# A change to a kernel

A Trainium2 kernel in raw Bass. Each change is traced through the code before it is run; then its result is given, and at the end why.

## The inputs

From the reference program:

~~~python
D_MODEL = 1024
BATCH = 1
SEQ = 512
DEPTH = 1
DEC_BATCH = 8
DEC_SEQ = 1
PAST_LEN = 2048
PAGE_SIZE = 128
HEAD_DIM = D_MODEL // 16
NSA_HEADS = 8
NSA_KV_HEADS = 2
NSA_GROUP = NSA_HEADS // NSA_KV_HEADS
MLSTM_HEADS = 4
POOL_GROUPS = 4
NSA_W = NSA_HEADS * HEAD_DIM
KV_W = NSA_KV_HEADS * HEAD_DIM
MLSTM_W = MLSTM_HEADS * HEAD_DIM
POOL_W = POOL_GROUPS * HEAD_DIM
MIX_W = NSA_W + MLSTM_W + POOL_W
IN_SPLITS = (NSA_W, 6 * KV_W, 3 * NSA_HEADS, 3 * MLSTM_W, 2 * MLSTM_HEADS, MLSTM_W, POOL_W)
IN_W = NSA_W + 6 * KV_W + 3 * NSA_HEADS + 3 * MLSTM_W + 2 * MLSTM_HEADS + MLSTM_W + POOL_W
CMP_STRIDE = 16
CMP_LEN = 2 * CMP_STRIDE
SLC_BLOCK = 64
SLC_RATIO = SLC_BLOCK // CMP_STRIDE
N_SEL = 16
WINDOW = 512
Q_BLOCK = 128
MLSTM_CHUNK = 64
POOL_WINDOWS = (2, 4, 8, 16)
POOL_STATE = 15
D_FF = 2816
FFN_CONV = 3
RMS_EPS = 1e-6
NEG = -1e30
FORCE = 1e6
kernel_name = 'hybrid_nsa_mlstm_pool_decoder_step'
~~~

The reference program's inputs, by name, type and shape:

~~~text
x_prompt: float32 [1, 512, 1024]
x_sample: float32 [8, 1, 1024]
cache_k: float32 [1, 160, 128, 2, 2, 64]
cache_v: float32 [1, 160, 128, 2, 2, 64]
cache_win_k: float32 [1, 8, 512, 2, 64]
cache_win_v: float32 [1, 8, 512, 2, 64]
state_mlstm_C: float32 [1, 8, 4, 64, 64]
state_mlstm_n: float32 [1, 8, 4, 64]
state_mlstm_m: float32 [1, 8, 4]
state_pool: float32 [1, 8, 15, 256]
state_ffn_conv: float32 [1, 8, 2, 5632]
page_table: int32 [8, 16]
c_prompt: float32 [1, 1024]
c_sample: float32 [8, 1024]
norm1_g: float32 [1, 1024]
norm2_g: float32 [1, 1024]
ada_w: float32 [1, 1024, 6144]
ada_b: float32 [1, 6144]
w_in: float32 [1, 1024, 2592]
nsa_cmp_pos: float32 [1, 2, 32, 64]
nsa_cmp_w: float32 [1, 2, 64, 64]
nsa_cmp_b: float32 [1, 2, 64]
mlstm_gate_b: float32 [1, 8]
pool_w: float32 [1, 4, 64, 64]
pool_scale: float32 [1, 256]
w_out: float32 [1, 1024, 1024]
ffn_w_up: float32 [1, 1024, 5632]
ffn_conv_w: float32 [1, 3, 5632]
ffn_conv_b: float32 [1, 5632]
ffn_w_down: float32 [1, 2816, 1024]
final_g: float32 [1024]
~~~

## The kernel

This version passes the check below. Parts that the changes do not touch are left out, as marked.

~~~python
from contextlib import ExitStack
import numpy as np
import concourse.bass as bass
from concourse import mybir
F32 = mybir.dt.float32
F32R = mybir.dt.float32r
I32 = mybir.dt.int32
ALU = mybir.AluOpType
ACT = mybir.ActivationFunctionType
AX = mybir.AxisListType.X
P = 128
D = 1024
KD = D // P
S = 512
NB = 8
T = S + NB
# ... lines 17 to 19 left out
NH = 8
PAGE = 128
NPG = 16
NPHYS = 160
HALF = NPG // 2
NCB = 127
NCP = S // 16 - 1
# ... lines 27 to 30 left out
SCALE = HD ** -0.5
# ... lines 32 to 43 left out
def _layout(parts):
    at, out = 0, {}
# ... lines 46 to 49 left out
PAR, NPAR = _layout([("g1", 8), ("g2", 8), ("gf", 8), ("ada_b", 48), ("conv_w", 132), ("conv_b", 44), ("pool_s", 2),
                     ("wpos", 64), ("bk", 1), ("gate_b", 1), ("igb", 1), ("fgb", 1), ("c", 72),
                     ("cw", 256), ("bv", 128), ("pw", 256), ("mn", 64), ("mm", 1)])
CON, NCON = _layout([("ident", 128), ("ones", 128), ("mean", 128), ("cq", 128), ("ct", 128), ("cadd", 124), ("cmul", 124),
# ... lines 54 to 67 left out
ITEMS = PART1 + PART2 + LATE
# ... lines 69 to 73 left out
def places():
    out = []
    for g in range(NSLOT):
        turn = (g - N_A) % (RAW + EXTRA)
        if g < EARLY:
            out.append(("early", g))
        elif g >= NMAIN:
            out.append(("early", g - NMAIN))
        elif N_A <= g < len(PART1) and turn >= RAW:
            out.append(("extra", turn - RAW))
        elif N_A <= g < len(PART1):
            out.append(("raw", (N_A + turn) % RAW))
        else:
            out.append(("raw", g % RAW))
    return out
TOKEN_ITEMS = [n for n, (kind, t, _) in enumerate(PART1) if kind == "in" and t >= N_FM]
PLACE = places()
BEFORE = [max((o for o in range(g) if PLACE[o] == PLACE[g]), default=None) for g in range(NSLOT)]
def events(first, last):
    soft = {9: "slc_exp", 18: "flip"}
    out, pend = [], []
    for n in range(first, last):
        kind, t, _ = PART1[n]
        out.append(("lin", n))
        out += pend
# ... lines 99 to 110 stand in the diff
            out += pend
            pend = []
    return out + pend
EVENTS_A, EVENTS_B = events(0, N_A), events(N_A, len(PART1))
def trunk_kernel(nc, xT, wst, par_d, con_d, hot_d, ltri_d, pt_d, cacheA, cacheV, winK, winV, mC, mst, plst, ffst,
                 o_y, o_fm, o_vn, o_st, o_snv, o_wk, o_wv, o_C, o_m, o_pool, o_sC, o_sn, o_sm, o_spool, o_ffp, o_ffs):
    with ExitStack() as ctx:
        def sb(name, shape, dt=F32):
            return ctx.enter_context(nc.sbuf_tensor(name, shape, dt))
        def sem(name):
            return ctx.enter_context(nc.semaphore(name))
        base = -(-nc.sbuf_base // 32) * 32
        arena = sb("arena", [P, 30210])
        def at(name, col, shape, dt=F32):
            return nc.alloc_sbuf_tensor_at(name, shape, dt, offset=base + 4 * col)
        mix = arena[:, 0:4160].rearrange("p (k n) -> p k n", k=KD)
        hR = at("hR", 4160, [P, 2, KD, T], F32R)
        fR = at("fR", 12480, [P, 2, FH, T], F32R)
        big = arena[:, 12480:27464]
        pT = big[:, 0:17 * T].rearrange("p (t n) -> p t n", t=17)
        pages = big[:, 17 * T:17 * T + 2 * HALF * 384].rearrange("p (s j n) -> p s j n", s=2, j=HALF)
        early = [v[:, g * D:(g + 1) * D] for v in (big, arena[:, 4160:12480]) for g in range(EARLY // 2)]
        extra = [arena[:, 4160 + at:4160 + at + D] for at in (1024, 2048, 6144)]
# ... lines 134 to 150 left out
        qs = sb("qs", [P, NB, NH])
        sall_all = sb("sall", [P, NPG * P + NB])
        sall = sall_all[0:64, :]
        scm = sb("scm", [64, P])
        vc = sb("vc", [P, NB, P])
        ptt = sb("ptt", [1, NB * NPG], I32)
        def lay(at, parts):
            out = []
            for n in parts:
# ... lines 160 to 166 stand in the diff
        sn, gN, cout, smr, cst = lay(27464, [1152, 96, 260, 214, 1024])
        gN = gN.rearrange("p (i n) -> p i n", i=ST)
        cout = cout.rearrange("p (h n) -> p h n", h=4)
        tmpv = cst
        KEEP = 4160
        ctmp, kN, wj, dt_, wk, hN, r36, mro, hot = lay(KEEP, [1024, 1024, 1280, 1024, 256, 1024, 512, 512, HOT])
        mrow = arena[:, KEEP + 7168:KEEP + 8192].rearrange("p (a n) -> p a n", a=2)
        kN = kN.rearrange("p (t i n) -> p t i n", t=2, i=ST)
        dt_ = dt_.rearrange("p (a n) -> p a n", a=2)
        wj = (wj, arena[:, 0:1280])
        wk = [v.rearrange("p (j n) -> p j n", j=ST) for v in (wk, arena[:, 1280:1536])]
        hN = hN.rearrange("p (i n) -> p i n", i=ST)
        lfo, zro, bro = sq[:, 0, 0:S], sq[:, 1, 0:S], rstd[:, 0:S]
        pr, prT = lay(KEEP, [2048, 2048])
        md, pc = arena[:, KEEP + 5120:KEEP + 6144], arena[:, KEEP + 7168:KEEP + 7168 + 32 * NCP]
        mds = arena[:, KEEP + 8192:KEEP + 8208]
# ... lines 183 to 187 left out
        zp = (arena[:, KEEP + 3072:KEEP + 3072 + 15 + S], arena[:, 1400:1400 + 15 + S])
# ... lines 189 to 202 left out
        lateT = arena[:, 2264:2264 + D]
        kct = sb("kct", [P, P])
        pcT = sb("pcT", [P, 2, P])
        vcp = sb("vcp", [P, P])
        pooled = sb("pooled", [P, 2, P])
# ... lines 208 to 215 left out
        zsum = sb("zsum", [P, 2, NB])
        mout = sb("mout", [4, 2])
        mv = sb("mv", [P, 32])
        qc = sb("qc", [P, 16])
# ... lines 220 to 225 stand in the diff
        ssx = sb("ssx", [64, 16])
        ps = ctx.enter_context(nc.psum_tensor("ps", [P, 8, 512], F32))
        def con_(name, a=0, b=None, rows=P):
            at, n = CON[name]
            return con[0:rows, at + a:at + (n if b is None else b)]
        def par_(name, a=0, b=None, lo=0, hi=P):
            at, n = PAR[name]
            return par[lo:hi, at + a:at + (n if b is None else b)]
        ident = con_("ident")
# ... lines 235 to 249 left out
        cache_landed = [sem(f"cache_landed{i}") for i in range(2)]
        vcache_landed = [sem(f"vcache_landed{i}") for i in range(2)]
        win_landed, vwin_landed = sem("win_landed"), [sem(f"vwin_landed{i}") for i in range(2)]
        vmul_ready, vmul_used = sem("vmul_ready"), sem("vmul_used")
# ... lines 254 to 260 left out
        silu_exp, silu_ready = sem("silu_exp"), sem("silu_ready")
        xn_ready, h_sample = sem("xn_ready"), sem("h_sample")
        evac_act, evac_dve = sem("evac_act"), sem("evac_dve")
        qs_ready = sem("qs_ready")
        slc_scored, slc_evac = sem("slc_scored"), sem("slc_evac")
# ... lines 266 to 271 stand in the diff
                                                        sem("rt_evac"))
        act_step = sem("act_step")
        bc_evac = sem("bc_evac")
        bc_done, mscore_done, dmask_done, dt_done, w_done = (sem("bc_done"), sem("mscore_done"), sem("dmask_done"),
# ... lines 276 to 302 left out
        def raw_slot(g):
            kind, i = PLACE[g]
            return raw[:, i] if kind == "raw" else (early if kind == "early" else extra)[i].rearrange("p (k n) -> p k n", k=KD)
        def landed(g):
            kind, i = PLACE[g]
# ... lines 308 to 310 left out
        def raw_wait(eng, g):
            kind, i = PLACE[g]
            shared = EARLY_GROUP.count(EARLY_GROUP[i]) if kind == "early" else 1
            eng.wait_ge(landed(g), 16 * shared * PLACE[:g + 1].count(PLACE[g]))
# ... lines 315 to 321 left out
        OFF = [0, 512, 896, 1152]
        block = ctx.enter_context(nc.Block())
        @block.sync
        def _(sp):
# ... lines 326 to 336 left out
            def load_half(i):
                b, s = i // 2, i % 2
                if i >= 2:
                    sp.wait_ge(comp_done, i - 1)
                    sp.wait_ge(slc_scored, i - 1)
                for j, pg in enumerate(page_numbers(i)):
                    sp.dma_start(pages[:, s, j, :], cacheA[bass.ds(pg, 1), :, :].rearrange("a p n -> (a p) n"))\
                      .then_inc(cache_landed[s], 16)
# ... lines 345 to 356 left out
            sp.wait_ge(comp_done, 2 * NB)
# ... lines 358 to 448 left out
        def _(pool):
            G = nc.gpsimd
            pool.dma_start(ptt[:, :], pt_d).then_inc(table_landed, 16)
            nc.gpsimd.memset(qs[:, :, :], 0.0).then_inc(memset_done, 1)
            nc.gpsimd.memset(vm[:, :, :, HD:HD + 1], 1.0).then_inc(memset_done, 1)
# ... lines 454 to 466 stand in the diff
                ins.then_inc(pool_step, 1)
                pool.wait_ge(pool_step, chain[0])
            def pool_heads():
# ... lines 470 to 512 left out
        def _(pe):
            mm = nc.tensor.matmul
            def norm_sum(k):
                pe.wait_ge(sq_ready, k + 1)
                mm(ps[:, 4, 0:TH], con_("mean"), sq[:, k % 2, 0:TH], start=(k == 0), stop=(k == KD - 1))
                mm(ps[:, 5, 0:TH], con_("mean"), sq[:, k % 2, TH:T], start=(k == 0), stop=(k == KD - 1)).then_inc(sq_used, 1)
            def norm_total(n):
                pe.wait_ge(sum_ready, n * (KD - 1))
                mm(ps[:, 4, 0:TH], con_("mean"), rstd[:, 0:TH], start=True, stop=True)
                mm(ps[:, 5, 0:TH], con_("mean"), rstd[:, TH:T], start=True, stop=True).then_inc(total_done, 1)
            PASSES = [(0, 0), (0, 1), (1, 0)]
            def product(n):
                kind, t, chunks = ITEMS[n]
                a = 2 * (n % 2)
                if kind == "ada":
                    raw_wait(pe, n)
                    for k in range(KD):
                        last = mm(ps[strips[k % 4], a, 0:P], sc[:, k, :], raw_slot(n)[:, k, :], start=(k < 4), stop=(k >= 4))
                    last.then_inc(slot_done, 1)
                    return
                for j in range(chunks):
# ... lines 534 to 537 left out
                    if (kind, t) in (("in", 0), ("out", 0), ("up", 0)):
                        v = ("in", "out", "up").index(kind)
                        pe.wait_ge(h_hi, v * KD + j + 1)
                        pe.wait_ge(h_lo, v * KD + j + 1)
                    if kind in ("down0", "down1") and t == 0:
                        pe.wait_ge(f_lo, FH * (kind == "down1") + j + 1)
                    src = fR if kind[:4] == "down" else hR
                    for q, (wp, hp) in enumerate(PASSES):
                        for half in range(2):
                            last = mm(ps[:, a + half, 0:TH], wR[:, i % 2, wp, k, :], src[:, hp, j, half * TH:(half + 1) * TH],
                                      start=(j == 0 and q == 0), stop=(j == chunks - 1 and q == 2))
                    if k == KD - 1:
                        last.then_inc(slot_done, 1)
                    elif j == chunks - 1:
# ... lines 552 to 557 stand in the diff
            count = {"slc": 0, "turn": 0}
            def step(ev):
                if ev[0] == "lin":
                    n = ev[1]
# ... lines 562 to 571 left out
                elif ev[0] == "turn":
                    n = ev[1]
                    pe.wait_ge(evac_act, n + 1)
                    if count["turn"] >= 2:
                        pe.wait_ge(turn_evac, count["turn"] - 1)
                    mm(ps[:, 2 * (n % 2) + 1, 0:9], turned(n, count["turn"]), fold[:, 0:9], start=True, stop=True).then_inc(turn_done, 1)
                    count["turn"] += 1
                elif ev[0] == "tokens":
                    n = ev[1]
                    pe.wait_ge(evac_act, n + 1)
                    v = sq[:, n % 2, :]
                    for i in range(ST):
                        nc.tensor.transpose(ps[:, 2 * (n % 2), i * P:(i + 1) * P], v[:, i * P:(i + 1) * P], ident)
                    nc.tensor.transpose(ps[0:NB, 2 * (n % 2) + 1, 0:P], v[:, S:T], ident).then_inc(tokens_done, 1)
                elif ev[0] == "slc":
# ... lines 587 to 599 stand in the diff
                    for c in range(NPG):
                        nc.tensor.transpose(ps[:, 4 + c // 8, (c % 8) * 64:(c % 8 + 1) * 64], sall[:, c * P:(c + 1) * P],
                                            ident[0:64, 0:64])
                    for c in range(ST):
                        nc.tensor.transpose(ps[:, 6, c * 64:(c + 1) * 64], swin[0:64, c * P:(c + 1) * P], ident[0:64, 0:64])
                    nc.tensor.transpose(ps[0:NCB, 7, 0:64], scm[:, 0:NCB], ident[0:64, 0:64])
                    nc.tensor.transpose(ps[0:NB, 7, 64:128], sall[:, NPG * P:NPG * P + NB], ident[0:64, 0:64])
                    nc.tensor.transpose(ps[0:NB, 7, 128:192], swin[0:64, S:S + NB], ident[0:64, 0:64]).then_inc(spT_done, 1)
                elif ev[0] == "blocks":
                    b = ev[1]
# ... lines 610 to 624 stand in the diff
            pe.wait_ge(tokens_evac, len(TOKEN_ITEMS))
            pe.wait_ge(turn_evac, 16)
            pe.wait_ge(blocks_evac, NB)
            pe.wait_ge(cmp_evac, NB)
            pe.wait_ge(slc_evac, NE)
            for t in range(2):
                for i in range(ST):
                    last = nc.tensor.transpose(ps[:, 4 + t, i * P:(i + 1) * P], pT[:, T_MK + t, i * P:(i + 1) * P], ident)
            last.then_inc(kn_T, 1)
            for c, t in enumerate([T_MQ, T_MQ + 1, T_MK, T_MK + 1, T_G]):
                last = nc.tensor.transpose(ps[0:NB, c // 4, (c % 4) * P:(c % 4 + 1) * P], sT[:, t, :], ident)
            last.then_inc(sn_T, 1)
            for i in range(ST):
                last = nc.tensor.transpose(ps[:, 3, i * P:(i + 1) * P], pT[:, T_G, i * P:(i + 1) * P], ident)
            last.then_inc(g_T, 1)
            pe.wait_ge(pooled_ready, NB + 1)
            mm(ps[:, 6, 0:NCP], par_("cw", 0, P), pooled[:, 0, 0:NCP], start=True, stop=True)
            mm(ps[0:NCP, 6, P:2 * P], pooled[:, 1, 0:NCP], par_("cw", P, 2 * P), start=True, stop=False)
            mm(ps[0:NCP, 6, P:2 * P], con_("ones", 0, NCP, 1), par_("bv", hi=1), start=False, stop=True).then_inc(blocks_done, 1)
# ... lines 644 to 652 left out
            pe.wait_ge(blocks_evac, NB + 1)
            for c in range(4 * ST):
# ... lines 655 to 657 left out
                at = (c % 8) * 2 * NCP
                last = mm(ps[:, r // 2, at:at + 2 * NCP], pT[:, r, i * P:(i + 1) * P], kct[:, 64:64 + 2 * NCP],
# ... lines 660 to 663 left out
            for i in range(ST):
                last = nc.tensor.transpose(ps[:, 5, i * 36:(i + 1) * 36], r36[0:36, i * P:(i + 1) * P], ident[0:36, 0:36])
# ... lines 666 to 668 left out
            pe.wait_ge(blocks_evac, NB + 1)
            pe.wait_ge(hot_landed, 16)
            mm(ps[0:64, 6, 384:384 + NB], qs[:, :, :], sT[:, T_KS, :], start=True, stop=True)
            mm(ps[0:64, 6, 384 + NB:384 + 2 * NB], qs[:, :, :], sT[:, T_KW, :], start=True, stop=True).then_inc(snew_done, 1)
# ... lines 673 to 678 stand in the diff
                    pe.wait_ge(w_done, 4 * hh + 4)
                    if hh:
                        pe.wait_ge(num_evac, hh)
                for i in ((0, 1), (2,), (3,), ())[part]:
                    for j in range(i + 1):
                        at = OFF[j] + (i - j) * P
                        mm(ps[:, 6, i * 65:i * 65 + 65], wj[hh % 2][:, at:at + P], vm[:, j, hh, :], start=(j == 0), stop=(j == i))
                if part == 3:
                    for j in range(ST):
                        last = mm(ps[0:HD, 3, hh * 65:hh * 65 + 65], wk[hh % 2][:, j, :], vm[:, j, hh, :], start=(j == 0),
# ... lines 689 to 692 left out
            for q in range(21):
                if q < 16:
# ... lines 695 to 698 left out
                    mm(ps[:, 4 + q % 2, 0:S - j * P], pT[rows, T_MK + t, j * P:(j + 1) * P], pT[rows, T_MQ + t, j * P:S],
# ... lines 700 to 702 left out
                if q == 14:
                    pe.wait_ge(imp_in, 1)
                    pe.wait_ge(bc_evac, 4)
                    mm(ps[0:64, 7, 0:NCB], con_("grp", rows=64), scm[:, 0:NCB], start=True, stop=True).then_inc(imp_done, 1)
# ... lines 707 to 733 left out
            def flip(u):
# ... lines 735 to 745 left out
                nc.tensor.transpose(ps[0:NCP, 6, 0:P], pc[:, u, 0:NCP], ident).then_inc(t_done, 1)
            def values(u):
# ... lines 748 to 760 left out
                mm(out, vcp[0:NCP, rows], pcT[0:NCP, u % 2, :], start=False, stop=True).then_inc(pv_done, 1)
# ... lines 762 to 808 left out
        def _(act):
            A = nc.scalar.activation
            chain = [0]
            def link(ins):
                chain[0] += 1
                ins.then_inc(act_step, 1)
                act.wait_ge(act_step, chain[0])
# ... lines 816 to 823 left out
            def hi(i):
# ... lines 825 to 828 left out
                A(wR[:, i % 2, 0, :, :], raw[:, g % RAW, :, :], ACT.Identity).then_inc(hi_ready, 1)
            def normed(n, shift):
                act.wait_ge(h_sample, n + 1)
                A(hR[:, 0, :, S:T], sc2[:, :, 0:NB], ACT.Identity).then_inc(hs_hi, 1)
                for k in range(KD):
                    act.wait_ge(xn_ready, n * KD + k + 1)
# ... lines 835 to 840 stand in the diff
            act.wait_ge(var_ready, 1)
            A(rstd[:, :], rstd[:, :], ACT.Sqrt).then_inc(root_ready, 1)
            count = {"slc": 0, "ada": 0, "turn": 0}
            def step(ev):
                if ev[0] == "turn":
                    act.wait_ge(turn_done, count["turn"] + 1)
                    t = PART1[ev[1]][1]
                    A(mod[:, t, :], ps[:, 2 * (ev[1] % 2) + 1, 0:9], ACT.Identity, bias=par_("ada_b", t, t + 1)).then_inc(turn_evac, 1)
                    count["turn"] += 1
# ... lines 850 to 854 left out
                if ev[0] == "lin":
                    n = ev[1]
                    kind, t, _ = PART1[n]
                    if kind == "in" and n < SPLIT[-1] and SPLIT.index(n) + 1 < N_IN:
                        hi(SPLIT.index(n) + 1)
                    item_ready(act, n)
                    if kind == "ada":
                        if n >= N_A and n in BEFORE:
                            load_weights(BEFORE.index(n))
                        if count["ada"] >= 2:
                            act.wait_ge(turn_done, count["ada"] - 1)
                        A(turned(n, count["ada"]), ps[:, 2 * (n % 2), 0:P], ACT.Identity).then_inc(evac_act, 1)
# ... lines 867 to 870 left out
                    if t < N_FM:
                        A(sT[:, t, :], two[:, 1, TH - NB:TH], ACT.Identity, scale=scale)
                        A(pT[:, t, :].rearrange("p (a n) -> p a n", a=2), two, ACT.Identity, scale=scale).then_inc(evac_act, 1)
                    else:
                        if TOKEN_ITEMS.index(n) >= 2:
                            act.wait_ge(tokens_done, TOKEN_ITEMS.index(n) - 1)
                        A(sq[:, n % 2, :].rearrange("p (a n) -> p a n", a=2), two, ACT.Identity).then_inc(evac_act, 1)
                    if t == 3:
                        act.wait_ge(evac_act, n + 1)
                        act.wait_ge(memset_done, 2)
                        for hh in range(NH):
                            rows = hr[hh // G]
                            last = A(qs[rows, :, hh], sT[rows, hh % G, :], ACT.Identity)
                        last.then_inc(qs_ready, 1)
                elif ev[0] == "tokens":
                    n = ev[1]
# ... lines 887 to 889 left out
                    A(sn[0:NB, c * P:(c + 1) * P], ps[0:NB, 2 * (n % 2) + 1, 0:P], ACT.Identity)
                    one = ps[:, 2 * (n % 2), :]
                    if t < T_MV:
                        A(vn[:, :, (t - T_VS) * P:(t - T_VS + 1) * P], one.rearrange("p (i n) -> p i n", i=ST),
                          ACT.Identity).then_inc(tokens_evac, 1)
                    else:
                        if t == T_MV:
                            act.wait_ge(memset_done, 2)
                        v = one.rearrange("p (i a d) -> p i a d", i=ST, a=2)
                        A(vm[:, :, 2 * (t - T_MV):2 * (t - T_MV) + 2, 0:HD], v, ACT.Identity).then_inc(tokens_evac, 1)
                elif ev[0] == "slc":
# ... lines 901 to 931 stand in the diff
            last.then_inc(kn_evac, 1)
            act.wait_ge(sn_T, 1)
            A(sn[0:NB, 0:512], ps[0:NB, 0, :], ACT.Identity)
            last = A(sn[0:NB, 6 * P:7 * P], ps[0:NB, 1, 0:P], ACT.Identity)
# ... lines 936 to 938 left out
            act.wait_ge(blocks_done, NB + 1)
            for g in range(2):
                A(kct[hr[g], 64 + g * NCP:64 + (g + 1) * NCP], ps[hr[g], 6, 0:NCP], ACT.Identity, bias=par_("bk", lo=hr[g].start, hi=hr[g].stop))
            A(vcp[0:NCP, :], ps[0:NCP, 6, P:2 * P], ACT.Identity).then_inc(blocks_evac, 1)
            act.wait_ge(az_ready, 1)
            link(A(lfo[0:4, :], lfo[0:4, :], ACT.Exp, scale=-1.0))
            A(lfo[0:4, :], lfo[0:4, :], ACT.Ln, bias=1.0).then_inc(ln_ready, 1)
            for q in range(2):
                act.wait_ge(wsc_done, q + 1)
                A(sst[:, q * S:(q + 1) * S], ps[:, 2, :], ACT.Identity).then_inc(wsc_evac, 1)
                act.wait_ge(wsc_evac, q + 1)
                for j in range(4):
                    b = 4 * q + j
                    act.dma_start(swin[8 * b:8 * b + 8, 0:S], sst[40 * j:40 * j + 8, q * S:(q + 1) * S]).then_inc(w_moved[j], 16)
# ... lines 953 to 957 left out
            for q in range(16):
# ... lines 959 to 961 left out
                for head in ([0] if q == 0 else [hh + 1] if j == 2 and hh < 3 else []):
                    act.wait_ge(bc_done, head + 1)
                    A(mrow[:, head % 2, :], ps[:, 7, :], ACT.Identity).then_inc(bc_evac, 1)
# ... lines 965 to 970 left out
                if q == 11:
# ... lines 972 to 974 left out
                    A(scm[:, 0:NCB], scm[:, 0:NCB], ACT.Exp, bias=ssx[:, 1:2], scale=SCALE, accum_out=ssx[:, 2:3]).then_inc(sx_out, 1)
                if q == 13:
                    act.wait_ge(sx_in, 2)
                    A(swin[0:64, 0:T], swin[0:64, 0:T], ACT.Exp, bias=ssx[:, 4:5], scale=SCALE, accum_out=ssx[:, 5:6]).then_inc(sx_out, 1)
                if q == 14:
                    act.wait_ge(saz_ready, 1)
                    link(A(mv[:, 4:5], mv[:, 4:5], ACT.Exp, scale=-1.0))
                    A(mv[:, 4:5], mv[:, 4:5], ACT.Ln, bias=1.0).then_inc(sln_ready, 1)
# ... lines 983 to 997 left out
            for u in range(NU + 1):
                if u < NU:
# ... lines 1000 to 1003 left out
                    for r in range(2):
                        last = A(pr[:, u % 2, r, 0:(i + 1) * P], ps[:, 2 * (u % 2) + r, 0:(i + 1) * P], ACT.Exp,
                                 bias=nmx[:, u % 2, r:r + 1], scale=SCALE, accum_out=sm[:, u % 2, r:r + 1])
                    last.then_inc(p_exp, 1)
                if u >= 1:
# ... lines 1009 to 1013 left out
                    A(prT[:, v % 2, 0, 0:n], ps[:, 4, 0:n], ACT.Identity).then_inc(pt_act, 1)
            N2 = len(PART1)
            for k in range(KD):
                if k == 0:
                    act.wait_ge(mix_ready, 1)
                A(hR[:, 0, k, :], mix[:, k, :], ACT.Identity).then_inc(h_hi, 1)
            nhi = N_IN + 2
            for m, (kind, t, _) in enumerate(PART2):
# ... lines 1022 to 1030 left out
                if kind == "out":
                    act.wait_ge(x_ready, t + 1)
                    squares(1, t)
                    if t == KD - 1:
# ... lines 1035 to 1038 left out
                        A(lateT.rearrange("p (a n) -> p a n", a=2), ps[:, 6:8, :], ACT.Identity).then_inc(late_evac, 1)
                elif kind == "up":
# ... lines 1041 to 1048 left out
                    A(yab[:, b, :], zb[:, b, 2:T + 2], ACT.Identity, bias=par_("conv_b", t, t + 1),
                      scale=par_("conv_w", 3 * t + 2, 3 * t + 3)).then_inc(y_ready, 1)
# ... lines 1051 to 1055 left out
                    else:
# ... lines 1057 to 1059 left out
                        A(fR[:, 0, j % FH, :], yab[:, 1, :], ACT.Identity).then_inc(f_hi, 1)
# ... lines 1061 to 1066 left out
        def _(dve):
            V = nc.vector
            chain = [0]
            def link(ins):
                chain[0] += 1
                ins.then_inc(dve_step, 1)
                dve.wait_ge(dve_step, chain[0])
# ... lines 1074 to 1085 left out
            def normed(n, gain, scale, shift):
                link(V.scalar_tensor_tensor(ab[:, :, :], mod[:, scale:scale + KD, :], 1.0,
                                            par_(gain).unsqueeze(2).broadcast_to([P, KD, 9]), ALU.add, ALU.mult))
                link(V.tensor_tensor(sc2[:, :, 0:NB], x[:, :, S:T], rstd[:, S:T].unsqueeze(1).broadcast_to([P, KD, NB]), ALU.mult))
                link(V.tensor_tensor(sc2[:, :, 0:NB], sc2[:, :, 0:NB], ab[:, :, 1:9], ALU.mult))
                V.tensor_tensor(sc2[:, :, 0:NB], sc2[:, :, 0:NB], mod[:, shift:shift + KD, 1:9], ALU.add).then_inc(h_sample, 1)
                for k in range(KD + 1):
# ... lines 1093 to 1098 left out
                    else:
                        dve.wait_ge(h_hi, n * 2 * KD + k)
                        V.scalar_tensor_tensor(hR[:, 1, k - 1, 0:S], sq[:, (k - 1) % 2, 0:S], mod[:, shift + k - 1, 0:1],
                                               hR[:, 0, k - 1, 0:S].bitcast(F32), ALU.add, ALU.subtract)\
                            .then_inc(h_lo, 1)
# ... lines 1104 to 1120 stand in the diff
                        w = par_("wpos", 32 * kv + 16 * half, 32 * kv + 16 * half + 16).unsqueeze(1).broadcast_to([P, S // 16, 16])
                        o = tmp[:, 0:S].rearrange("p (n j) -> p n j", j=16)
# ... lines 1123 to 1145 stand in the diff
            dve.wait_ge(blocks_done, NB)
            dve.wait_ge(cmp_evac, NB)
            link(V.memset(kct[:, 64:64 + 2 * NCP], 0.0))
            V.tensor_tensor(pooled[:, :, 0:NCP], poolA[:, :, 0:NCP], poolB[:, :, 1:NCP + 1], ALU.add).then_inc(pooled_ready, 1)
            dve.wait_ge(pooled_ready, NB + 1)
# ... lines 1151 to 1153 left out
            link(V.tensor_scalar(r36[0:4, :], pT[0:4, T_G, 0:S], par_("gate_b", hi=4), None, ALU.add))
            link(V.tensor_scalar(bro[0:4, :], pT[32:36, T_G, 0:S], par_("gate_b", lo=32, hi=36), None, ALU.add))
# ... lines 1156 to 1171 left out
            def head_result(hh):
# ... lines 1173 to 1178 left out
                V.tensor_tensor(hN[:, :, hh * HD:(hh + 1) * HD], num[:, :, 0:HD], d4[:, 4:8].unsqueeze(2).broadcast_to([P, ST, HD]),
                                ALU.mult).then_inc(num_evac, 1)
                dve.wait_ge(num_evac, hh + 1)
            def samples_cmp_max():
                link(V.tensor_reduce(ssx[:, 0:1], scm[:, 0:NCB], AX, ALU.max))
                V.tensor_scalar(ssx[:, 1:2], ssx[:, 0:1], -SCALE, None, ALU.mult).then_inc(sx_in, 1)
            def samples_cmp_weights():
# ... lines 1186 to 1189 left out
                link(V.reciprocal(ssx[:, 9:10], ssx[:, 2:3]))
                V.tensor_scalar(scm[:, 0:NCB], scm[:, 0:NCB], ssx[:, 9:10], None, ALU.mult).then_inc(imp_in, 1)
                windows_moved(dve)
                link(V.memset(swin[0:64, 0:1], NEG))
# ... lines 1194 to 1200 stand in the diff
            def samples_gates():
                dve.wait_ge(rows_moved, 16 * 48)
                dve.wait_ge(rec_landed, 32)
                link(V.tensor_tensor(mv[:, 0:1], smr[:, 144:145], par_("igb"), ALU.add))
                link(V.tensor_tensor(mv[:, 1:2], smr[:, 145:146], par_("fgb"), ALU.add))
                V.scalar_tensor_tensor(mv[:, 4:5], mv[:, 1:2], -1.0, mv[:, 1:2], ALU.mult, ALU.max).then_inc(saz_ready, 1)
            def samples_decay():
                dve.wait_ge(sln_ready, 1)
                link(V.scalar_tensor_tensor(mv[:, 1:2], mv[:, 1:2], 0.0, mv[:, 4:5], ALU.min, ALU.subtract))
                link(V.tensor_tensor(mv[:, 2:3], mv[:, 1:2], par_("mm"), ALU.add))
# ... lines 1211 to 1285 left out
            V.tensor_scalar(ssx[:, 7:8], ssx[:, 6:7], -SCALE, None, ALU.mult).then_inc(sx_in, 1)
# ... lines 1287 to 1391 left out
            def residual(m, gate, done):
                kind, t, _ = PART2[m]
# ... lines 1394 to 1407 left out
            for m, (kind, t, _) in enumerate(PART2):
# ... lines 1409 to 1421 left out
                elif kind == "up":
# ... lines 1423 to 1433 left out
                    if b == 0:
                        last.then_inc(silu_in, 1)
                        dve.wait_ge(silu_out, j + 1)
                        dve.sem_inc(y_used, 1)
                    else:
# ... lines 1439 to 1443 left out
                        dve.sem_inc(y_used, 1)
# ... lines 1445 to 1457 left out
def _constants():
    c = np.zeros((P, NCON), np.float32)
    def put(name, a, rows=P):
        at, n = CON[name]
# ... lines 1462 to 1494 left out
def _params(w):
    p = np.zeros((P, NPAR), np.float32)
    def put(name, a, rows=slice(0, P)):
        at, n = PAR[name]
# ... lines 1499 to 1507 left out
    wpos = np.asarray(w["nsa_cmp_pos"])[0].transpose(2, 0, 1)
# ... lines 1509 to 1519 left out
    cw = np.zeros((P, 2, P), np.float32)
# ... lines 1521 to 1529 left out
    put("mm", np.tile(np.asarray(w["state_mlstm_m"])[0].T.reshape(32, 1), (4, 1)))
# ... lines 1531 to 1593 left out
~~~

## The check

Each version is built for the chip and then run in the instruction-level simulator with its race detector on. The run must end, and the outputs must be finite and agree with the reference within bounds. A version can fail by a data race, a semaphore race, a deadlock, NaN or inf, wrong values, a read of memory that it has not written, or a refusal by the build. The simulator fills memory that was never written with NaN and refuses most reads of bytes that still belong to an earlier tile.

## Change 1, to the kernel above

~~~diff
--- before.py
+++ after.py
@@ -99,12 +99,17 @@
         pend = [("turn", n)] if kind == "ada" else []
         if n - N_A in soft:
             out.append(("soft", soft[n - N_A]))
+        if (kind, t) == ("in", 3):
+            pend.append(("q",))
         if kind == "in" and 4 <= t < 4 + 2 * NB:
             b = (t - 4) // 2
             out.append(("slc", b, t % 2))
             if t % 2:
-                out.append(("blocks", b))
                 pend.append(("cmp", b))
+                if b:
+                    out.append(("blocks", b - 1))
+            if (b, t % 2) == (NB - 1, 1):
+                pend.append(("blocks", b))
         if kind == "in" and t >= N_FM:
             pend.append(("tokens", n))
         if n == 15:
@@ -160,7 +165,9 @@
                 out.append(arena[:, at:at + n])
                 at += n
             return out
-        tmp, poolA, poolB, sst, modn = lay(0, [1024, 256, 256, 2176, 256])
+        qw, poolA, poolB, scs, modn, sst = lay(0, [17 * P - 112, P, P, 2 * P, 256, 1024])
+        tmp = qw[:, 0:S]
+        scs = scs.rearrange("p (a n) -> p a n", a=2)
         poolA = poolA.rearrange("p (k n) -> p k n", k=2)
         poolB = poolB.rearrange("p (k n) -> p k n", k=2)
         modn = modn.rearrange("p (a n) -> p a n", a=2)
@@ -220,6 +227,7 @@
         shh = sb("shh", [P, 16])
         hs8 = sall_all[64:64 + NB, 0:4 * HD]
         fold = sb("fold", [P, 32])
+        place = arena[:, 28712:28896]
         strips = [slice(32 * j, 32 * j + 32) for j in range(4)]
         emos = sb("emos", [P, 2, NB])
         sg = sb("sg", [64, 4])
@@ -266,6 +274,8 @@
         comp_done, pooled_ready = sem("comp_done"), sem("pooled_ready")
         blocks_done, blocks_evac = sem("blocks_done"), sem("blocks_evac")
         cmp_scored, cmp_evac, sst_moved = sem("cmp_scored"), sem("cmp_evac"), sem("sst_moved")
+        cwT_done, cwT_evac, wq_done, qw_ready, scm_ready = (sem("cwT_done"), sem("cwT_evac"), sem("wq_done"), sem("qw_ready"),
+                                                            sem("scm_ready"))
         kn_T, sn_T, g_T, kn_evac, sn_evac, g_exp = (sem("kn_T"), sem("sn_T"), sem("g_T"), sem("kn_evac"),
                                                     sem("sn_evac"), sem("g_exp"))
         az_ready, ln_ready, rows_ready, r_T, rt_evac = (sem("az_ready"), sem("ln_ready"), sem("rows_ready"), sem("r_T"),
@@ -454,13 +464,12 @@
             def value_products(h):
                 b, s = h // 2, h % 2
                 pool.wait_ge(cache_landed[s], 16 * HALF * (b + 1))
-                for w in range(2):
-                    if h or w:
-                        pool.wait_ge(vmul_used, 2 * h + w)
-                    nc.gpsimd.tensor_tensor(tmpv.rearrange("p (a n j) -> p a n j", a=HALF, j=16),
-                                            pages[:, s, :, 2 * P:3 * P].rearrange("p a (n j) -> p a n j", j=16),
-                                            par_("wpos", 32 + 16 * w, 48 + 16 * w).unsqueeze(1).unsqueeze(1).broadcast_to([P, HALF, 8, 16]),
-                                            ALU.mult).then_inc(vmul_ready, 1)
+                if h:
+                    pool.wait_ge(vmul_used, h)
+                nc.gpsimd.tensor_tensor(tmpv.rearrange("p (a n j) -> p a n j", a=HALF, j=16),
+                                        pages[:, s, :, 2 * P:3 * P].rearrange("p a (n j) -> p a n j", j=16),
+                                        par_("wpos", 32, 48).unsqueeze(1).unsqueeze(1).broadcast_to([P, HALF, 8, 16]),
+                                        ALU.mult).then_inc(vmul_ready, 1)
             chain = [0]
             def link(ins):
                 chain[0] += 1
@@ -552,6 +561,7 @@
                         last.then_inc(item_done, 1)
             pe.wait_ge(con_landed, 16)
             pe.wait_ge(par_landed, 16)
+            nc.tensor.transpose(ps[:, 6, 0:P], par_("cw", 0, P), ident).then_inc(cwT_done, 1)
             for k in range(KD):
                 norm_sum(k)
             pe.wait_ge(silu_ready, 1)
@@ -587,13 +597,25 @@
                     _, b, s = ev
                     pe.wait_ge(cache_landed[s], 16 * HALF * (b + 1))
                     pe.wait_ge(qs_ready, 1)
-                    if count["slc"]:
-                        pe.wait_ge(slc_evac, count["slc"])
+                    if count["slc"] >= 2:
+                        pe.wait_ge(slc_evac, count["slc"] - 1)
                     count["slc"] += 1
-                    for j in range(2):
-                        last = mm(ps[0:NH, 6 + j, :].rearrange("p (j n) -> p j n", j=4), qs[:, b, :],
-                                  pages[:, s, 4 * j:4 * j + 4, P:2 * P], start=True, stop=True)
+                    for j in range(4):
+                        mm(ps[strips[j], 6, s * 256:s * 256 + 256].rearrange("p (a n) -> p a n", a=2), qs[:, b // 4 * 4:b // 4 * 4 + 4, :],
+                           pages[:, s, 2 * j:2 * j + 2, P:2 * P], start=True, stop=True)
+                    pe.wait_ge(qw_ready, 1)
+                    if b >= 2:
+                        pe.wait_ge(cmp_evac, b - 1)
+                    for j in range(16):
+                        at = b % 2 * P + s * 64
+                        last = mm(ps[strips[j % 4], 4, at:at + 64].rearrange("p (a n) -> p a n", a=HALF),
+                                  qw[:, j * P + b * 16:j * P + b * 16 + 32], pages[:, s, :, j:P:16], start=(j < 4), stop=(j >= 12))
                     last.then_inc(slc_scored, 1)
+                elif ev == ("q",):
+                    pe.wait_ge(qs_ready, 1)
+                    pe.wait_ge(cwT_evac, 1)
+                    mm(ps[:, 4, 256:256 + 64], kct[:, 0:P], qs[:, :, :], start=True, stop=True)
+                    mm(ps[0:64, 4, 320:321], qs[:, :, :], par_("bk"), start=True, stop=True).then_inc(wq_done, 1)
                 elif ev == ("soft", "flip"):
                     pe.wait_ge(mmix_ready, 1)
                     pe.wait_ge(sp_ready, 1)
@@ -610,15 +632,15 @@
                     pe.wait_ge(pooled_ready, b + 1)
                     if b:
                         pe.wait_ge(blocks_evac, b)
-                        pe.wait_ge(cmp_evac, b)
-                    mm(ps[:, 4, 0:NCB], par_("cw", 0, P), pooled[:, 0, 0:NCB], start=True, stop=True)
-                    mm(ps[0:NCB, 5, 0:P], pooled[:, 1, 0:NCB], par_("cw", P, 2 * P), start=True, stop=False)
+                    mm(ps[0:NCB, 5, 0:P], pooled[:, b % 2, 0:NCB], par_("cw", P, 2 * P), start=True, stop=False)
                     mm(ps[0:NCB, 5, 0:P], con_("ones", 0, NCB, 1), par_("bv", hi=1), start=False, stop=True)\
                         .then_inc(blocks_done, 1)
                 elif ev[0] == "cmp":
                     b = ev[1]
-                    pe.wait_ge(blocks_evac, b + 1)
-                    mm(ps[0:NH, 4, 0:NCB], qs[:, b, :], kct[:, 0:NCB], start=True, stop=True).then_inc(cmp_scored, 1)
+                    pe.wait_ge(cmp_evac, b + 1)
+                    mm(ps[0:64, 7, 0:NCB], place[:, 56 - 8 * b:120 - 8 * b], scs[:, b % 2, 0:NCB], start=(b == 0), stop=False)
+                    mm(ps[0:64, 7, 0:NCB], place[:, 120 - 8 * b:184 - 8 * b], scs[:, b % 2, 1:NCB + 1], start=False, stop=(b == NB - 1))\
+                        .then_inc(cmp_scored, 1)
             for ev in EVENTS_A:
                 step(ev)
             pe.wait_ge(evac_act, N_A)
@@ -673,6 +695,8 @@
             def row_broadcast(hh):
                 if hh:
                     pe.wait_ge(bc_evac, hh)
+                else:
+                    pe.wait_ge(scm_ready, 1)
                 mm(ps[:, 7, :], hot[0:4, hh * P:(hh + 1) * P], mro[0:4, :], start=True, stop=True).then_inc(bc_done, 1)
             def head_sums(hh, part):
                 if part == 0:
@@ -835,6 +859,8 @@
                     A(hR[:, 0, k, 0:S], sq[:, k % 2, 0:S], ACT.Identity, bias=mod[:, shift + k, 0:1]).then_inc(h_hi, 1)
             act.wait_ge(par_landed, 16)
             A(sc2[:, :, :], par_("c").rearrange("p (k n) -> p k n", k=KD), ACT.Exp, scale=-1.0).then_inc(silu_exp, 1)
+            act.wait_ge(cwT_done, 1)
+            A(kct[:, 0:P], ps[:, 6, 0:P], ACT.Identity).then_inc(cwT_evac, 1)
             for k in range(KD):
                 act.wait_ge(x_landed, 16 * KD)
                 squares(0, k)
@@ -901,31 +927,32 @@
                     _, b, s = ev
                     count["slc"] += 1
                     act.wait_ge(slc_scored, count["slc"])
-                    if b and s == 0:
-                        act.wait_ge(sst_moved, 32 * b)
-                    for j in range(2):
-                        at = (2 * s + j) * 512
-                        last = A(sst[0:NH, at:at + 512], ps[0:NH, 6 + j, :], ACT.Identity)
-                    last.then_inc(slc_evac, 1)
+                    if b >= 2 and s == 0:
+                        act.wait_ge(sst_moved, 64 * (b - 1))
+                    at = b % 2 * S + s * 256
+                    A(sst[:, at:at + 256], ps[:, 6, s * 256:s * 256 + 256], ACT.Identity).then_inc(slc_evac, 1)
+                    if s:
+                        if b >= 2:
+                            act.wait_ge(cmp_scored, b - 1)
+                        A(scs[:, b % 2, :], ps[:, 4, b % 2 * P:b % 2 * P + P], ACT.Identity).then_inc(cmp_evac, 1)
+                        act.wait_ge(slc_evac, 2 * b + 2)
+                        for j in range(4):
+                            r = 32 * j + b % 4 * 8
+                            act.dma_start(sall[8 * b:8 * b + 8, 0:2048].rearrange("p (s j n) -> p s j n", s=2, j=4)[:, :, j, :],
+                                          sst[r:r + 8, b % 2 * S:b % 2 * S + S].rearrange("p (s n) -> p s n", s=2)).then_inc(sst_moved, 16)
                 elif ev[0] == "blocks":
                     act.wait_ge(blocks_done, ev[1] + 1)
-                    A(kct[:, 0:NCB], ps[:, 4, 0:NCB], ACT.Identity, bias=par_("bk"))
                     A(vc[0:NCB, ev[1], :], ps[0:NCB, 5, 0:P], ACT.Identity).then_inc(blocks_evac, 1)
-                elif ev[0] == "cmp":
-                    b = ev[1]
-                    act.wait_ge(cmp_scored, b + 1)
-                    A(sst[0:NH, 2048:2048 + NCB], ps[0:NH, 4, 0:NCB], ACT.Identity).then_inc(cmp_evac, 1)
-                    act.wait_ge(cmp_evac, b + 1)
-                    act.wait_ge(slc_evac, 2 * b + 2)
-                    act.dma_start(sall[8 * b:8 * b + 8, 0:2048], sst[0:NH, 0:2048]).then_inc(sst_moved, 16)
-                    act.dma_start(scm[8 * b:8 * b + 8, 0:NCB], sst[0:NH, 2048:2048 + NCB]).then_inc(sst_moved, 16)
+                elif ev == ("cmp", NB - 1):
+                    act.wait_ge(cmp_scored, NB)
+                    A(scm[:, 0:NCB], ps[0:64, 7, 0:NCB], ACT.Identity, bias=ssx[:, 14:15]).then_inc(scm_ready, 1)
                 elif ev == ("soft", "slc_exp"):
                     act.wait_ge(sx_in, 3)
                     A(sall[:, :], sall[:, :], ACT.Exp, bias=ssx[:, 7:8], scale=SCALE, accum_out=ssx[:, 8:9]).then_inc(sx_out, 1)
             for ev in EVENTS_A:
                 step(ev)
             act.wait_ge(kn_T, 1)
-            act.wait_ge(sst_moved, 32 * NB)
+            act.wait_ge(sst_moved, 64 * NB)
             act.wait_ge(pooled_ready, NB + 1)
             for t in range(2):
                 last = A(kN[:, t, :, :], ps[:, 4 + t, :].rearrange("p (i n) -> p i n", i=ST), ACT.Identity)
@@ -1104,17 +1131,25 @@
                         dve.wait_ge(h_lo, n * 2 * KD + k)
             def half_sums(h):
                 b, s = h // 2, h % 2
-                dve.wait_ge(cache_landed[s], 16 * HALF * (b + 1))
-                for w, dst in enumerate((poolA, poolB)):
-                    ww = par_("wpos", 16 * w, 16 * w + 16).unsqueeze(1).unsqueeze(1).broadcast_to([P, HALF, 8, 16])
-                    link(V.tensor_tensor(tmp.rearrange("p (a n j) -> p a n j", a=HALF, j=16),
-                                         pages[:, s, :, 0:P].rearrange("p a (n j) -> p a n j", j=16), ww, ALU.mult))
-                    link(V.tensor_reduce(dst[:, 0, 64 * s:64 * s + 64], tmp.rearrange("p (n j) -> p n j", j=16), AX, ALU.add))
-                    dve.wait_ge(vmul_ready, 2 * h + w + 1)
-                    V.tensor_reduce(dst[:, 1, 64 * s:64 * s + 64], tmpv.rearrange("p (n j) -> p n j", j=16), AX, ALU.add)\
-                        .then_inc(vmul_used, 1)
-                dve.wait_ge(vmul_used, 2 * h + 2)
-                dve.sem_inc(comp_done, 1)
+                dve.wait_ge(vmul_ready, h + 1)
+                V.tensor_reduce(poolA.rearrange("p k n -> p (k n)")[:, 64 * s:64 * s + 64], tmpv.rearrange("p (n j) -> p n j", j=16),
+                                AX, ALU.add).then_inc(vmul_used, 1)
+                v = pages[:, s, :, 2 * P:3 * P].rearrange("p a (n j) -> p a n j", j=16)
+                link(V.tensor_tensor(v, v, par_("wpos", 48, 64).unsqueeze(1).unsqueeze(1).broadcast_to([P, HALF, 8, 16]), ALU.mult))
+                V.tensor_reduce(poolB.rearrange("p k n -> p (k n)")[:, 64 * s:64 * s + 64].rearrange("p (a n) -> p a n", a=HALF), v,
+                                AX, ALU.add).then_inc(comp_done, 1)
+                dve.wait_ge(comp_done, h + 1)
+                dve.wait_ge(vmul_used, h + 1)
+            def sample_query():
+                dve.wait_ge(wq_done, 1)
+                wq = ps[:, 4, 256:320].rearrange("p (b h) -> p b h", b=NB).unsqueeze(1).broadcast_to([P, 16, NB, NH])
+                q4 = qw[:, 0:16 * P].rearrange("p (j b w h) -> p j b w h", j=16, b=NB, w=2)
+                V.memset(qw[:, 16 * P:16 * P + 16], 0.0)
+                V.tensor_copy(ssx[:, 14:15], ps[0:64, 4, 320:321])
+                for w in range(2):
+                    c = par_("wpos", 16 * w, 16 * w + 16).unsqueeze(2).unsqueeze(2).broadcast_to([P, 16, NB, NH])
+                    last = V.tensor_tensor(q4[:, :, :, w, :], wq, c, ALU.mult)
+                last.then_inc(qw_ready, 1)
             def prompt_sums():
                 for kv, src in enumerate((pT[:, T_KC, 0:S], pT[:, T_VC, 0:S])):
                     for half, dst in enumerate((poolA, poolB)):
@@ -1123,23 +1158,28 @@
                         link(V.tensor_tensor(o, src.rearrange("p (n j) -> p n j", j=16), w, ALU.mult))
                         link(V.tensor_reduce(dst[:, kv, 0:S // 16], o, AX, ALU.add))
             link(V.memset(sc[:, :, :], 0.0))
+            link(V.memset(place[:, :], 0.0))
             dve.wait_ge(silu_exp, 1)
             link(V.tensor_scalar(sc2[:, :, :], sc2[:, :, :], 1.0, None, ALU.add))
             link(V.reciprocal(sc2[:, :, :], sc2[:, :, :]))
             dve.wait_ge(con_landed, 16)
-            V.tensor_reduce(fold[:, :], ident.rearrange("p (j c) -> p c j", j=4), AX, ALU.add)
+            link(V.tensor_reduce(fold[:, :], ident.rearrange("p (j c) -> p c j", j=4), AX, ALU.add))
+            V.tensor_copy(place[:, 56:64], fold[:, 0:8])
+            V.tensor_copy(place[:, 120:128], fold[:, 8:16])
             V.tensor_tensor(sc[:, :, 0:9], sc2[:, :, :], par_("c").rearrange("p (k n) -> p k n", k=KD), ALU.mult).then_inc(silu_ready, 1)
             root(0)
             half_sums(0)
             dve.wait_ge(turn_evac, 16)
             dve.wait_ge(x_landed, 16 * KD)
             normed(0, "g1", 8, 0)
+            sample_query()
             for b in range(NB):
                 for h in range(2 * b + (b == 0), 2 * b + 2):
                     half_sums(h)
-                if b:
-                    dve.wait_ge(blocks_done, b)
-                V.tensor_tensor(pooled[:, :, 0:NCB], poolA[:, :, 0:NCB], poolB[:, :, 1:NCB + 1], ALU.add).then_inc(pooled_ready, 1)
+                if b >= 2:
+                    dve.wait_ge(blocks_done, b - 1)
+                V.tensor_tensor(pooled[:, b % 2, 0:NCB], poolA.rearrange("p k n -> p (k n)")[:, 0:NCB],
+                                poolB.rearrange("p k n -> p (k n)")[:, 1:NCB + 1], ALU.add).then_inc(pooled_ready, 1)
                 dve.wait_ge(pooled_ready, b + 1)
             dve.wait_ge(evac_act, N_A)
             prompt_sums()
@@ -1194,7 +1234,8 @@
                 link(V.tensor_reduce(ssx[:, 3:4], swin[0:64, 0:T], AX, ALU.max))
                 V.tensor_scalar(ssx[:, 4:5], ssx[:, 3:4], -SCALE, None, ALU.mult).then_inc(sx_in, 1)
             dve.wait_ge(snew_done, 1)
-            dve.wait_ge(sst_moved, 32 * NB)
+            dve.wait_ge(sst_moved, 64 * NB)
+            dve.wait_ge(scm_ready, 1)
             link(V.tensor_tensor(sall[:, NPG * P:NPG * P + NB], ps[0:64, 6, 384:384 + NB], con_("newm", rows=64), ALU.add))
             link(V.tensor_tensor(swin[0:64, S:T], ps[0:64, 6, 384 + NB:384 + 2 * NB], con_("newm", rows=64), ALU.add))
             q_, k_, v_ = smr[:, 0:64], smr[:, 64:128], smr[:, 128:144]
~~~

### Trace

1. Hunks in order.
- Events: adds `("q",)` after "in" tile 3, moves `blocks` one sample later, and puts the last `blocks` in `pend`.
- Arena 0:4160: qw 0-2064, poolA 2064-2192, poolB 2192-2320, scs 2320-2576, modn 2576-2832, sst 2832-3856. `place` sits at 28712-28896.
- Five semaphores are added. Pool makes one value product per half.
- PE: cw transpose to bank 6, packed slc scores in bank 6, cmp partials in bank 4, wq in bank 4 columns 256:321, placement sums in bank 7, values only in bank 5. `row_broadcast` waits on scm_ready.
- ACT: cw evacuation, sst and scs double-buffered by b%2, four DMAs per sample on sst_moved, and scm from bank 7.
- DVE: new `half_sums`, `sample_query`, `place` fill, pooled slots, and totals of 64 * NB.

2. Widths. The farthest qw read is j=15, b=7: 1920+112 = 2032, to 2064. The width is 17*128-112 = 2064, and `memset(qw[:, 16*P:16*P+16], 0.0)` covers the tail. For j<15 the extra 16 columns belong to the next b or the next j, and are written and finite. All 32 rows of each strip are therefore written.

3. `place`. `fold[p,c]` is 1 where p mod 32 = c. Columns 56:64 hold c=0..7 and 120:128 hold c=8..15. For b=0 the slices are 56:120 and 120:184; for b=3, 32:96 and 96:160; for b=7, 0:64 and 64:128. Each catches one group and puts head h in output row 8b+h. The memset is linked, and the copies precede the silu_ready instruction that PE waits for. `place` lies over cout; the cout writers are left out.

4. Is the compressed score the same algebra? kct holds the transpose of cw, so `mm(..., kct, qs)` gives cw·q. qw multiplies by the wpos values of w=0 and w=1. scs columns 0:127 and 1:128 give block n and n+1, as poolA[n]+poolB[n+1] did. The bk product arrives as the bias ssx[:,14:15]. Each DVE product reads one PSUM tensor only, which is legal.

5. Bank 7 accumulates over eight cmp events, with start only at b=0's first matmul. Does another start land there between? Linear items use banks 0-3, slc 4 and 6, values 5. No printed writer of bank 7 intervenes, and `row_broadcast(0)` waits for scm_ready.

6. Bank 4 and bank 6 starts. For slc, j<4 starts one group per strip, and j>=12 ends it before the other 64-column half begins. The has_written clear for the quadrant touches finished sums only. The values survive.

7. Value sums. Pool waits cache_landed and writes tmpv; DVE waits `vmul_ready, h + 1`, reduces tmpv, then overwrites pages columns 2P:3P in place. Pool's read of those columns is complete by then. PE reads 0:P and P:2P only. The reload needs comp_done i-1, now raised by the last reduce. Pool's next write to tmpv waits `vmul_used, h`. This closes.

8. Pooled slots. At b=2 DVE waits blocks_done 1, so slot 0 is free; at b=7 it waits 6, so blocks 5 has read slot 1. PE at tile 19 issues slc(7,1), then blocks 6 (needs pooled_ready 7, DVE's b=6), then after the next item cmp 7 and blocks 7. No cycle forms. `("q",)` comes after lin 4 and before slc(0,0), so qw_ready can be met.

9. prompt_sums writes tmp over qw[:, 0:512]. It starts after evac_act N_A. Tile 20 follows tile 19's slc(7,1) on PE if PART1 keeps tile order, which the token tile arithmetic suggests; PE completes matmuls in order, so qw is then free. The PART1 list is left out.

10. The slc evacuation. PE now waits only `slc_evac, count - 1` once count is 2 or more. slc 1 (b=0, s=1) can write bank 6 columns 256:512 while ACT reads 0:256 of that bank. The bytes are disjoint, but the Trainium skill's PSUM page counts two engines in one bank and quadrant as a collision whatever the columns. Bank 4 has the same shape between b-1's evacuation and b's first product. A whole linear item of about 48 matmuls lies between the two slc events, so an actual overlap needs ACT to be late; it is possible but not certain.

11. sst reuse. ACT writes `sst[:, at:at + 256]` with at = b%2*512+s*256. For b=0 it issues four DMAs of +16 each: total 64. For b=1 the wait is skipped (b<2), slot 1 is filled and four more DMAs go out: possible total 128. Nothing between the two issues waits for b=0's DMAs; the waits there include slc_scored, cmp_scored and slc_evac.

12. At b=2, s=0 ACT waits `sst_moved, 64 * (b - 1)` = 64, then overwrites slot 0. Must the 64 come from b=0? Eight DMAs are in flight on one semaphore. 48 from b=0 plus 16 from b=1 meets it, as do partial engine counts. The DMA page of the Trainium skill says completion is not FIFO per issuing engine, and that two in-flight DMAs on one semaphore can satisfy a wait before the first has landed.

13. Does another line order b=0's DMAs before that wait? DVE's and ACT's waits for 64 * NB come much later, and `w_moved` belongs to the windows. None closes it. The earlier code waited 32 * b with exactly 32 * b issued, which only full completion could satisfy. The middle trip, b=5, waits 256 with 320 issued, and b=7 waits 384 with 448 issued: the same ambiguity. The final wait of 512 is the full total and is sound.

14. The DMA shapes are sound: source rows 32j + b%4*8, two runs of 256, and destination (s, j, n) inside 2048. scs reuse at b waits cmp_scored b-1, which covers cmp b-2.

15. Remaining arena moves. modn, and sst for the windows at 2832-3856, lie over later mix rows; their other users and waits are left out, so nothing rests on them.

16. Weighing. The certain fault is the sst_moved threshold: from b=2 a wait can be met by different increments, and sst may be overwritten under an unfinished DMA. The shared-bank evacuation depends on timing and touches disjoint bytes, so it ranks second. Numerically the version would likely be right on an ordinary schedule. The forecast is a semaphore race on sst_moved at b=2.

Verdict before the run: it fails with a semaphore race (chance of passing: 13 in 100).

### Result

The version failed with a data race.

~~~text
PsumBankConflict: PSUM bank conflict (core 0): PE WRITE(ps) and the earlier Activation READ(ps) both use PSUM bank 6, partitions 0-31, and nothing orders them: the earlier instruction is Activation instruction #77 and engine PE is only synchronized with Activation instructions through #74.
Prior Instruction I-9757 : ACT Activation wait:S[slc_scored]>=1 out=[dt.float32@arena_set+2832:[[30210, 128], [1, 256]]] in=[dt.float32@ps_set+3072:[[4096, 128], [1, 256]], 0, 1, 0] func=ActivationFunctionType.Identity  update:S[slc_evac]++1
Current Instruction I-3128 :  PE Matmult wait:S[qs_ready]>=1 out=[dt.float32@ps_set+3328:[[4096, 32], [1, 256]]] in=[dt.float32@arena_set+24520:[[30210, 128], [384, 2], [1, 128]], dt.float32@qs_set:[[64, 128], [1, 32]]] start_tensor_calc=True stop_tensor_calc=True tile_size=(128, 32) tile_position=(0, 0) 
~~~

## Trying a fix

Step 10 found it: slc(0,1)'s first product (I-3128, offset 3328) meets ACT's read of columns 0:256 (I-9757, offset 3072) in bank 6. PE must wait for every earlier slc_evac. Steps 11 to 13's sst_moved ambiguity needs full totals; waiting before each issue keeps both sst slots.

~~~diff
--- before.py
+++ after.py
@@ -598,6 +598,6 @@
                     pe.wait_ge(cache_landed[s], 16 * HALF * (b + 1))
                     pe.wait_ge(qs_ready, 1)
-                    if count["slc"] >= 2:
-                        pe.wait_ge(slc_evac, count["slc"] - 1)
+                    if count["slc"]:
+                        pe.wait_ge(slc_evac, count["slc"])
                     count["slc"] += 1
                     for j in range(4):
@@ -928,6 +928,4 @@
                     count["slc"] += 1
                     act.wait_ge(slc_scored, count["slc"])
-                    if b >= 2 and s == 0:
-                        act.wait_ge(sst_moved, 64 * (b - 1))
                     at = b % 2 * S + s * 256
                     A(sst[:, at:at + 256], ps[:, 6, s * 256:s * 256 + 256], ACT.Identity).then_inc(slc_evac, 1)
@@ -937,4 +935,6 @@
                         A(scs[:, b % 2, :], ps[:, 4, b % 2 * P:b % 2 * P + P], ACT.Identity).then_inc(cmp_evac, 1)
                         act.wait_ge(slc_evac, 2 * b + 2)
+                        if b:
+                            act.wait_ge(sst_moved, 64 * b)
                         for j in range(4):
                             r = 32 * j + b % 4 * 8
~~~

Each slc event now follows the previous bank 6 read. Bank 4 is already ordered, since cmp(b) waits for cmp_evac b+1 before slc(b+1,0). Each sst_moved wait equals everything issued, so it proves full completion before slot reuse. No cycle appears, because the DMAs depend only on finished evacuations. The left-out writers of cout and the arena overlays remain the main risk of a hidden second fault; a pass is more likely than not. Chance of passing: 73 in 100.

The patched version passed the check.

The run confirms that the reported pair is gone and that no other checked fault shows; the patched version was not run on a chip. The `slc_evac` wait cures the fault and gives up evacuating one half while PE scores the next. The `sst_moved` hunk keeps both slots but gives up having two samples' DMAs in flight; no run tested it alone. Bank 4 needed no mend.

## Why change 1 failed

The PSUM page of the Trainium skill decides by bank and quadrant, whatever the columns. Before the change `if count["slc"]: pe.wait_ge(slc_evac, count["slc"])` ordered each product after every earlier evacuation.

On a chip an overlap raises `PSUM_COLLISION`, and colliding reads mostly return wrong data, so the missing order is a real hazard. Whether the two accesses meet in time there is not run.

The trace in hindsight. Step 10 found the exact pair, slc 1 writing columns 256:512 of bank 6 while ACT reads 0:256, and cited the right rule. It then called the overlap "possible but not certain" because ACT would have to be late, and step 16 ranked it second for touching disjoint bytes. The check asks whether a wait orders the two accesses, not whether they overlap in time. The reported fault is met at the second slc event, where the `>= 2` guard skips the wait; step 12's needs b=2, s=0.

Step 10 was wrong that bank 4 has the same shape: the cmp event of sample b-1 comes before sample b's first product on PE and waits for `cmp_evac` to reach b, so that evacuation is ordered.

Steps 11 to 13 were right about the threshold: at b=2 the wait for 64 had up to 128 in flight. Step 11 was wrong in listing `cmp_scored` among the waits between the first two issues, since that wait starts at b=2. The patched version waits for each full total before it issues more, so it does not have that fault. The failing run stopped at sample 0, so it does not show that fault. Step 16's error was to rank the unordered bank 6 accesses second and to forecast the race at b=2.

To carry over. When a change splits one PSUM bank by columns into two buffers and relaxes the wait by one trip, look for a wait, direct or through other waits, that orders the two engines' accesses to the same bank and quadrant, reads and writes alike. If there is none, rank that fault by the first trip it occurs on, not by how likely the two are to overlap in time.
